# A change to a kernel

A Trainium2 kernel in raw Bass. Each change is traced through the code before it is run; then its result is given, and at the end why.

## The inputs

From the reference program:

~~~python
D_MODEL = 1024
BATCH = 1
SEQ = 1024
DEPTH = 2
N_A = max(1, DEPTH // 2)
N_B = DEPTH - N_A
D_CONV = D_MODEL
CONV_K = 3
N_HEADS = 16
HEAD_DIM = D_MODEL // N_HEADS
D_ATTN = N_HEADS * HEAD_DIM
Q_BLOCK = 128
EPS = 1e-6
DEPTH_2 = 1
CHUNK = 64
POOL_WINDOWS = (2, 4, 8, 16)
N_POOL_GROUPS = len(POOL_WINDOWS)
POOL_GROUP_DIM = D_MODEL // 8
POOL_DIM = N_POOL_GROUPS * POOL_GROUP_DIM
N_HEADS_2 = 8
HEAD_DIM_2 = D_MODEL // 16
V_HEAD_DIM = 2 * HEAD_DIM_2
QK_DIM = N_HEADS_2 * 2 * HEAD_DIM_2
V_DIM = N_HEADS_2 * V_HEAD_DIM
IN_DIM = POOL_DIM + 2 * QK_DIM + V_DIM
D_FF = 4 * D_MODEL
N_BRANCHES = 2
_drawn_inputs = setup_inputs
def setup_inputs(seed=0):
    out = dict(first_inputs(seed))
    for name, value in second_inputs(seed + 1).items():
        if name != "x":
            out[name + "_2"] = value
    return out
def setup_inputs(seed=0):
    import zlib
    import numpy as np
    out = dict(_drawn_inputs(seed))
    spreads = {}
    factors = {'a_mod_b': 3.24,
     'a_norm_g': 3.092,
     'kv_mod_b': 8.0,
     'kv_norm_g': 8.0,
     'b_mod_b': 7.354,
     'b_norm_g': 8.0,
     'g_k_2': 3.519,
     'g_sub_2': 2.973,
     'b_gate_2': 8.0,
     'pool_scale_2': 3.918}
    for name, (base, spread) in spreads.items():
        noise = np.random.default_rng([zlib.crc32(name.encode()), seed]).standard_normal(out[name].shape)
        drawn = base * np.exp(spread * noise) if base else spread * noise
        out[name] = __import__('jax').numpy.asarray(drawn.astype(out[name].dtype))
    for name, factor in factors.items():
        out[name] = (out[name] * factor).astype(out[name].dtype)
    return out
~~~

## The kernel

This version passes the check below. Parts that the changes do not touch are left out, as marked.

~~~python
from contextlib import ExitStack
import numpy as np
import concourse.bass as bass
from concourse import mybir
F32 = mybir.dt.float32
F32R = mybir.dt.float32r
ALU = mybir.AluOpType
ACT = mybir.ActivationFunctionType
AX_X = mybir.AxisListType.X
ds = bass.ds
P = 128
D = 1024
S = 1024
KT = D // P
ST = S // P
HALF = 512
DFF = 4 * D
FFQ = DFF // D
# ... lines 19 to 25 left out
C_BOUT = C_QZ + 2 * KT
C_POOL = C_BOUT + KT
# ... lines 28 to 36 left out
C_WO = C_AB + KT
C_FF = C_WO + KT
N_CHUNKS = C_FF + FFQ * 2 * KT
DOWN = FFQ * KT
UPS = DFF // (2 * P)
# ... lines 42 to 55 left out
PADW = 16
# ... lines 57 to 60 left out
USED = {}
_at = (1, 1, 1)
for _name, *_k in _USES:
    USED[_name] = _at
# ... lines 65 to 74 left out
class Links:
    def __init__(self, eng, sem):
        self.eng, self.sem, self.n = eng, sem, 0
# ... lines 78 to 80 left out
    def end(self, rounds):
# ... lines 82 to 102 left out
B_FIRST = ((0, 0, 0, 0, 0), (0, 4, 2, 0, 0), (0, 4, 2, 0, 0), (0, 4, 2, 0, 0),
           (0, 4, 2, 0, 0), (0, 9, 3, 0, 0), (0, 10, 2, 0, 4), (0, 18, 2, 0, 0))
B_FIRST_HALF = {4: 1, 6: 2, 7: 3}
# ... lines 106 to 111 stand in the diff
          (0, 6, 2, 0, 0), (0, 6, 2, 0, 0), (0, 6, 2, 0, 0), (0, 0, 0, 0, 0))
B_LAST_HALF = {3: 0, 6: 1}
NB = 2 * NG
# ... lines 115 to 124 left out
def block_kernel(nc, xt, cb, vecs, consts, mods, wst, out):
    with ExitStack() as ctx:
        def sem(name):
            return ctx.enter_context(nc.semaphore(name))
        at = [nc.sbuf_base]
        def place(name, cols, dt=F32, where=at):
# ... lines 131 to 135 left out
        X_AT = at[0]
        X = place("X", KT * S)
        at[0] = (at[0] + 127) // 128 * 128
        HH = place("HH", KT * S, F32R)
        HL_AT = at[0]
        HL = place("HL", KT * S, F32R)
        WR0 = place("WR0", D)
        WR0_AT = at[0] - 4 * D
        WH = [place(f"WH{i}", D, F32R) for i in range(2)]
        WH_AT = [at[0] - 8 * D, at[0] - 4 * D]
        WL = [place(f"WL{i}", D, F32R) for i in range(2)]
        WL_AT = [at[0] - 8 * D, at[0] - 4 * D]
        VEC = place("VEC", NV)
        at[0] = (at[0] + 127) // 128 * 128
        MOD_AT = at[0]
        MOD = place("MOD", N_MODS)
        COEF = place("COEF", 4 * KT + 32)
# ... lines 153 to 159 left out
        SM = place("SM", 16)
# ... lines 161 to 167 left out
        TMP, TMP_AT = [], []
# ... lines 169 to 178 left out
        XSQ = nc.alloc_sbuf_tensor_at("XSQ", [P, KT * S], F32, offset=HL_AT)
# ... lines 180 to 182 left out
        GH = place("GH", KT * S, F32R)
        GL = place("GL", KT * S, F32R)
# ... lines 185 to 204 left out
        XAT = (X_AT + 127) // 128 * 128
        def kt_at(base, k):
            return base + 4 * S * k
# ... lines 208 to 212 left out
        STG = {name: [nc.alloc_sbuf_tensor_at(f"STG{name}{i}", [P, S], F32, offset=at + 4 * S * n)
# ... lines 214 to 227 left out
        def at_bytes(name, offset, cols, dt=F32):
            return nc.alloc_sbuf_tensor_at(name, [P, cols], dt, offset=offset)
        U_RAW = [[kt_at(XAT, 4 * i + m) for m in range(2)] for i in range(2)]
        U_RAW = [[at_bytes(f"uRAW{i}{m}", a, D) for m, a in enumerate(pair)] for i, pair in enumerate(U_RAW)]
# ... lines 232 to 238 stand in the diff
        UC = [at_bytes(f"uC{i}", kt_at(XAT, 6 + i), S) for i in range(2)]
        UQ = [at_bytes(f"uQ{i}", TMP_AT[1 + 2 * i], S) for i in range(2)]
        r = [MOD_AT]
        dBD = place("dBD", P, F32, r)
        PS = ctx.enter_context(nc.psum_tensor("PS", [P, 8 * HALF], F32))
        PAIR = [PS[:, p * S:(p + 1) * S] for p in range(4)]
        OSUM = (S + HALF, 2 * S + HALF)
        OSUM_LAST = (2 * S, 2 * S + HALF)
        TB = 3 * S
        OB = 3 * S + HALF
        def scratch(name):
# ... lines 250 to 256 stand in the diff
        def turned_blocks(n, base=TB):
            return PS[:, base:base + n * P].rearrange("p (k q) -> p k q", q=P)
        def turn_bank(t, h, g):
# ... lines 260 to 267 left out
        def kt(t, i):
            return t[:, i * S:(i + 1) * S] if isinstance(i, int) else t[:, ds(i * S, S)]
# ... lines 270 to 273 left out
        def up_bank(i):
            return PS[:, U_BANK[i] * HALF:(U_BANK[i] + 1) * HALF]
        def right(i, kp, low=False, plain=False):
            t = (HLF, GLF)[kp // 2] if plain else ((HH, GH), (HL, GL))[low][kp // 2]
            return t[:, i * S + kp % 2 * HALF:i * S + (kp % 2 + 1) * HALF]
        def scaled_x(c):
            return kt(((HHF, HLF), (GHF, GLF))[c >= 6][c % 2], KT - 1)
        def scaled_half(kp, i, j):
            return scaled_x(2 * kp + i)[:, j * HALF:(j + 1) * HALF]
        P1C, U2 = (kt(GHF, KT - 1)[:, j * HALF:(j + 1) * HALF] for j in range(2))
# ... lines 284 to 297 stand in the diff
        ld_k = [sem(f"ld_k{i}") for i in range(KT)]
        ld_mod = [sem(f"ld_mod{i}") for i in range(2)]
        mod_done = sem("mod_done")
        ld_w1 = sem("ld_w1")
        sq_pair = sem("sq_pair")
        ld_w = sem("ld_w")
        w_hi = sem("w_hi")
        w_lo = sem("w_lo")
        chunk_done = sem("chunk_done")
        free = [sem(f"free{p}") for p in range(3)]
# ... lines 308 to 388 left out
        d_st = sem("d_st")
        ab_ld = [sem(f"ab_ld{i}") for i in range(2)]
        ab_m = sem("ab_m")
# ... lines 392 to 399 stand in the diff
        r_lo = sem("r_lo")
        wo_read = sem("wo_read")
        ss_half = sem("ss_half")
        ld_up = [sem(f"ld_up{i}") for i in range(2)]
        up_s = sem("up_s")
        up_hi = sem("up_hi")
        up_lo = sem("up_lo")
        up_p = sem("up_p")
        up_c = sem("up_c")
# ... lines 409 to 418 stand in the diff
        x_new = sem("x_new")
        block = ctx.enter_context(nc.Block())
        @block.sync
        def _(sp):
            def load_w(c, at=None):
                sp.wait_ge(w_lo, c)
                sp.dma_start(WR0[:, :], row(wst, c if at is None else at)).then_inc(ld_w, 16)
            def load_moved(c):
                if isinstance(c, int) and C_GA2 <= c < C_AB:
# ... lines 428 to 583 left out
            for n in range(KT):
# ... lines 585 to 587 left out
                if n < KT - 1:
                    load_w(C_AB + 3 + n)
                sp.dma_start(kt(X, n), x_d[n]).then_inc(ld_xr, 16)
            def load_up(n):
                for m in range(2):
# ... lines 593 to 677 stand in the diff
                for l, rr, a, z in ((lh, RH, start, False), (lh, RL, False, False), (ll, RH, False, stop)):
                    for q in (0, HALF):
                        last = pe.matmul(PS[:, dst0 + q:dst0 + q + HALF], l, rr[:, k * S + q:k * S + q + HALF],
                                         start=a, stop=z)
                return last
            def step(c, slot, pair, RH, RL, k, nk=KT, read=None):
                if k == 0:
                    pe.wait_ge(w_hi, c + 1)
                    pe.wait_ge(w_lo, c + 1)
# ... lines 687 to 1103 left out
            def up_pair(n):
                for i in range(7):
                    pe.wait_ge(up_hi, 7 * n + (i + 1))
                    pe.wait_ge(up_lo, 7 * n + (i + 1))
                    if i:
                        pe.wait_ge(up_e, 9 * (n - 1) + U_FREE[i])
                    else:
                        pe.wait_ge(up_c, n)
                    product(i, range(4)).then_inc(up_p, 1)
# ... lines 1113 to 1127 left out
            pe.wait_ge(r_lo, 21)
            for i in range(7):
                product(i, (2,))
                pe.wait_ge(r_lo, 21 + i + 1)
                product(i, (3,)).then_inc(up_p, 1)
                if i == 2:
                    pe.wait_ge(ss_half, 1)
                    half_squares(1)
            with pe.Fori(0, (UPS - 2) // 2) as i:
# ... lines 1137 to 1187 stand in the diff
            def split_w(c, slot):
                if isinstance(c, int) and c == 0:
                    act.wait_ge(ld_w, 16)
                else:
                    act.wait_ge(ld_w, 16 * c)
                    act.wait_ge(chunk_done, c)
                act.activation(WH[slot][:, :], WR0[:, :], ACT.Identity).then_inc(w_hi, 1)
# ... lines 1195 to 1206 left out
            def operand_hi(name, k, own):
# ... lines 1208 to 1210 left out
                src = STG[name][k % 4] if k < KT - 2 else own[k % 2]
# ... lines 1212 to 1217 left out
            for k in range(KT):
                act.wait_ge(ld_x[k // 2], 16)
                ins = act.activation(kt(XSQ, k), kt(X, k), ACT.Square)
# ... lines 1221 to 1232 left out
            def first_input(k):
# ... lines 1234 to 1237 left out
                if k == 3:
# ... lines 1239 to 1241 left out
                    for m in range(2):
                        ins = act.activation(SM[:, 12 + m:13 + m], PS[:, 3 * S + m * HALF:3 * S + m * HALF + 1], ACT.Identity)
# ... lines 1244 to 1610 left out
            def right_hi(kp, i):
                if i in R_TURN:
                    act.wait_ge(r_t, 4 * kp + R_TURN[i])
                    src = right(i, kp, plain=True)
                else:
                    act.wait_ge(r_g, 2 * kp + 1 + (i > 0))
                    src = scaled_half(kp, *((0, 0), (1, 0), None, None, (1, 1))[i])
                if kp == 2:
                    act.wait_ge(wo_read, i + 1)
                act.activation(right(i, kp), src, ACT.Identity).then_inc(r_hi, 1)
            def up_weights_hi(n, par, half, i, first=False):
                if i in U_SUM:
                    act.wait_ge(up_s, 4 * n + U_SUM[i])
                    act.activation(UH[i][:, :], ULF[i][:, :], ACT.Identity).then_inc(up_hi, 1)
                    return
                act.wait_ge(ld_up[par], 32 * half + 32)
# ... lines 1627 to 1633 stand in the diff
                act.activation(by_blocks(UH[i]), src, ACT.Identity).then_inc(up_hi, 1)
            for c in range(KT - 2):
                wait_new(c)
                if c in (2, 4):
                    act.wait_ge(r_lo, 7 * (c // 2))
# ... lines 1639 to 1662 left out
            def first_copy(n, first=False):
                act.wait_ge(up_p, 7 * n + 1)
                if first:
                    act.wait_ge(r_lo, 28)
                else:
                    act.wait_ge(up_e, 9 * (n - 1) + 2)
                act.activation(P1C, up_bank(0), ACT.Identity).then_inc(up_c, 1)
            def hidden(n, m, first=False):
# ... lines 1671 to 1681 stand in the diff
                for i in range(2 if first else 0, 5):
                    up_weights_hi(n + 1, par, half, i)
                hidden(n, 0, first)
                for i in range(5, 7):
                    up_weights_hi(n + 1, par, half, i)
                hidden(n, 1, first)
            act.wait_ge(ss, 5)
            act.activation(TP[:, 0:HALF], PS[:, 7 * HALF:8 * HALF], ACT.Ln, bias=EPSC[:, 0:1], scale=1.0 / D).then_inc(ss_half, 1)
# ... lines 1690 to 1693 left out
            act.activation(TP[:, HALF:S], PS[:, 7 * HALF:8 * HALF], ACT.Ln, bias=EPSC[:, 0:1], scale=1.0 / D).then_inc(ss_half, 1)
            act.wait_ge(ss_half, 2)
            act.activation(TP, TP, ACT.Exp, scale=-0.5).then_inc(rs, 1)
            up_pair(0, 1, 0, first=True)
            with act.Fori(0, (UPS - 2) // 2) as i:
# ... lines 1699 to 1722 stand in the diff
            def mul_mul(dst, src, scalar, other):
                return dve.scalar_tensor_tensor(out=dst, in0=src, scalar=scalar, in1=other, op0=ALU.mult, op1=ALU.mult)
            def mul_add(dst, src, scalar, other):
                return dve.scalar_tensor_tensor(out=dst, in0=src, scalar=scalar, in1=other, op0=ALU.mult, op1=ALU.add)
            def low(dst, value, high):
                return dve.tensor_tensor(dst, value, high.bitcast(F32), ALU.subtract)
            def add_square(n, acc, src):
# ... lines 1730 to 1733 left out
            def fill_lo(name, n_rs, scale, shift=None, before=None):
                for k in range(KT + 1):
# ... lines 1736 to 1743 left out
                    if k:
# ... lines 1745 to 1747 left out
                        if shift is None:
                            lo = dve.tensor_tensor(kt(HL, k - 1), tmp, hi, ALU.subtract)
                        else:
                            lo = dve.scalar_tensor_tensor(out=kt(HL, k - 1), in0=tmp, scalar=col(MOD, shift + k - 1),
                                                          in1=hi, op0=ALU.add, op1=ALU.subtract)
                        lo.then_inc(f_lo, 1)
            def operand_lo(name, k, own):
                dve.wait_ge(f_hi, FILL[name] + k + 1)
                src = STG[name][k % 4] if k < KT - 2 else own[k % 2]
                low(kt(HL, k), src[:, :], kt(HH, k)).then_inc(f_lo, 1)
            def coefficients(a, g, c, done=False):
                ins = dve.scalar_tensor_tensor(out=COEF[:, c:c + KT], in0=MOD[:, a:a + KT], scalar=1.0,
# ... lines 1760 to 2125 left out
            def add_new(c):
                at, _ = out_pair("wo", C_WO, c)
                dve.wait_ge(chunk_done, C_WO + c + 2)
                dve.tensor_tensor(kt(X, c), PAIR[at], kt(X, c), ALU.add).then_inc(free[at], 1)
            def turn_right(kp, i):
                if kp == 2:
                    dve.wait_ge(wo_read, i + 1)
                dst = right(i, kp, plain=True)
                if i == 2:
                    dve.wait_ge(r_g, 2 * kp + 1)
                    ins = dve.tensor_tensor(dst, scaled_half(kp, 0, 1), scaled_half(kp, 0, 0), ALU.subtract)
                elif i == 3:
                    dve.wait_ge(r_g, 2 * kp + 2)
                    dve.wait_ge(r_t, 4 * kp + 1)
                    ins = dve.tensor_tensor(dst, scaled_half(kp, 1, 1), right(2, kp, plain=True), ALU.subtract)
                elif i == 5:
                    ins = dve.tensor_tensor(dst, scaled_half(kp, 1, 1), scaled_half(kp, 0, 1), ALU.subtract)
                else:
                    dve.wait_ge(r_t, 4 * kp + 2)
                    ins = dve.tensor_tensor(dst, scaled_half(kp, 1, 0), right(3, kp, plain=True), ALU.subtract)
                ins.then_inc(r_t, 1)
            def right_lo(kp, i):
                dve.wait_ge(r_hi, 7 * kp + i + 1)
                dst = right(i, kp, True)
                src = right(i, kp, plain=True) if i in R_TURN else scaled_half(kp, *((0, 0), (1, 0), None, None, (1, 1))[i])
# ... lines 2151 to 2171 left out
                right_lo(2, i)
            for i in R_TURN:
                turn_right(3, i)
# ... lines 2175 to 2197 stand in the diff
                fill(0)
                dve.wait_ge(up_p, 7 * n + 4)
                dve.tensor_tensor(U2, up_bank(3), P1C, ALU.add).then_inc(up_e, 1)
                dve.wait_ge(up_e, e + 2)
                dve.tensor_tensor(UC[0][:, upper], up_bank(2), U2, ALU.add).then_inc(up_e, 1)
                fill(1)
                dve.wait_ge(up_p, 7 * n + 5)
                dve.wait_ge(up_e, e + 3)
                dve.tensor_tensor(UC[0][:, upper], up_bank(4), UC[0][:, upper], ALU.add).then_inc(up_e, 1)
                if first:
                    dve.wait_ge(rs, 4)
                dve.wait_ge(up_e, e + 4)
                relu_scaled(n, 0)
                fill(2)
                dve.wait_ge(up_p, 7 * n + 6)
                dve.tensor_tensor(U3, up_bank(5), U2, ALU.add).then_inc(up_e, 1)
                if not first:
                    dve.wait_ge(up_q, 2 * n)
                dve.wait_ge(up_e, e + 6)
                dve.tensor_tensor(UC[1][:, upper], up_bank(2), U3, ALU.add).then_inc(up_e, 1)
                fill(3)
                dve.wait_ge(up_p, 7 * n + 7)
                dve.tensor_tensor(UC[1][:, lower], up_bank(6), U3, ALU.add).then_inc(up_e, 1)
                dve.wait_ge(up_e, e + 8)
# ... lines 2222 to 2248 stand in the diff
                pool.wait_ge(w_hi, c + 1)
                pool.tensor_tensor(WL[slot][:, :], WR0[:, :], WH[slot][:, :].bitcast(F32), ALU.subtract).then_inc(w_lo, 1)
            split_w(0, 0)
            pool.wait_ge(w_hi, 2)
            pool.tensor_tensor(WL[1][:, :], WR1[:, :], WH[1][:, :].bitcast(F32), ALU.subtract).then_inc(w_lo, 1)
            last = C_QZ + 2
            split_w(2, 0)
            pool.wait_ge(w_hi, 4)
            pool.tensor_tensor(WL[1][:, :], WR3[:, :], WH[1][:, :].bitcast(F32), ALU.subtract).then_inc(w_lo, 1)
# ... lines 2258 to 2305 left out
            def up_weights(n, par, first=False):
                (a11, a12), (a21, a22) = [[alternate(raw, j) for j in range(2)] for raw in U_RAW[par]]
                def lo(i, src=None):
                    pool.wait_ge(up_hi, 7 * n + (i + 1))
                    pool.tensor_tensor(by_blocks(UL[i]), by_blocks(ULF[i]) if src is None else src,
                                       by_blocks(UH[i]).bitcast(F32), ALU.subtract).then_inc(up_lo, 1)
                def combine(i, one, two, op, back=None):
                    if not first:
                        pool.wait_ge(up_p, 7 * (n - 1) + (i + 1))
                    if back:
                        pool.wait_ge(up_s, 4 * n + back)
                    pool.tensor_tensor(by_blocks(ULF[i]), one, two, op).then_inc(up_s, 1)
# ... lines 2318 to 2326 left out
                if first:
                    pool.wait_ge(chunk_done, C_FF)
                combine(4, a12, s2, ALU.subtract, back=2)
                lo(3)
                combine(5, a11, a21, ALU.subtract)
                lo(4)
                lo(5)
                lo(6, a22)
            up_weights(0, 0, first=True)
            up_weights(1, 1)
# ... lines 2337 to 2350 stand in the diff
    a[:, :, :k // P] = w.reshape(k // P, P, n // P, P).transpose(2, 1, 0, 3)
    return a.reshape(n // P, P, D)
def _columns(v):
    return np.asarray(v).reshape(-1, P).T
def kernel(**inputs):
# ... lines 2356 to 2383 left out
    wst = np.stack(parts)
# ... lines 2385 to 2389 left out
    two = lambda v: np.concatenate([v, v])
    cols = {
# ... lines 2392 to 2420 left out
~~~

## The check

Each version is built for the chip and then run in the instruction-level simulator with its race detector on. The run must end, and the outputs must be finite and agree with the reference within bounds. A version can fail by a data race, a semaphore race, a deadlock, NaN or inf, wrong values, a read of memory that it has not written, or a refusal by the build. The simulator fills memory that was never written with NaN and refuses most reads of bytes that still belong to an earlier tile.

## Change 1, to the kernel above

~~~diff
--- before.py
+++ after.py
@@ -106,6 +106,9 @@
 U_BANK = (2, 3, 4, 5, 6, 0, 1)
 U_FREE = (0, 1, 7, 2, 4, 6, 8)
 U_SUM = {2: 1, 3: 2, 4: 3, 5: 4}
+R_STORED = (0, 1, 3, 4, 2, 5, 6)
+DOWNS = 2 * FFQ * KT // 2
+PASS = KT // 2
 R_TURN = {2: 1, 3: 2, 5: 3, 6: 4}
 B_HALF = {2: 0, 4: 1, 6: 2, 7: 3}
 B_LAST = ((0, 4, 2, 0, 0), (0, 4, 2, 0, 0), (0, 4, 2, 0, 0), (0, 4, 2, 0, 0),
@@ -232,7 +235,19 @@
         u_slots = (TMP_AT[0], kt_at(XAT, 2), kt_at(XAT, 3), WR0_AT, WH_AT[1], WL_AT[1], TMP_AT[2])
         UH = [at_bytes(f"uH{i}", a, HALF, F32R) for i, a in enumerate(u_slots)]
         UL = [at_bytes(f"uL{i}", a + 4 * HALF, HALF, F32R) for i, a in enumerate(u_slots)]
-        WL0F = at_bytes("WL0F", WL_AT[0], D)
+        UT = [at_bytes(f"uT{i}", a, S) for i, a in enumerate((WH_AT[0], WL_AT[0]))]
+        ext = [HL_AT - 4 * S, HL_AT + 4 * S * (KT - 1)]
+        D_RAW = [at_bytes(f"dRAW{i}", kt_at(XAT, i), S) for i in range(2)]
+        d_slots = [a + 4 * HALF * i for a in (*ext, kt_at(XAT, 4), kt_at(XAT, 5)) for i in range(2) if (a, i) != (ext[1], 1)]
+        DH = [at_bytes(f"dH{i}", a, HALF // 2, F32R) for i, a in enumerate(d_slots)]
+        DL = [at_bytes(f"dL{i}", a + 2 * HALF, HALF // 2, F32R) for i, a in enumerate(d_slots)]
+        DLF = [at_bytes(f"dLF{i}", a + 2 * HALF, HALF // 2) for i, a in enumerate(d_slots)]
+        d_sums = [a + 4 * HALF * i
+                  for a in (kt_at(XAT, 2), kt_at(XAT, 3), TMP_AT[0], WR0_AT, WH_AT[1], WL_AT[1], TMP_AT[2],
+                            kt_at(XAT, 6), kt_at(XAT, 7), TMP_AT[4] + 4 * PADW, TMP_AT[1], TMP_AT[3], WH_AT[0], WL_AT[0])
+                  for i in range(2)]
+        DM = [[at_bytes(f"dM{m}{i}", d_sums[7 * m + (i + 6) % 7 if m == 2 else 7 * m + i], HALF) for i in range(7)]
+              for m in range(PASS)]
         ULF = [at_bytes(f"uLF{i}", a + 4 * HALF, HALF) for i, a in enumerate(u_slots)]
         HHF, HLF, GHF, GLF = (at_bytes(n, a, KT * S) for n, a in
                               (("HHF", HL_AT - 4 * KT * S), ("HLF", HL_AT), ("GHF", GL_AT - 4 * KT * S), ("GLF", GL_AT)))
@@ -250,7 +265,7 @@
             return nc.dram_tensor(name, [KT, P, S], F32, kind="Internal").ap()
         k_hi, k_lo = (scratch(n) for n in ("k_hi", "k_lo"))
         x_f = scratch("x_f")
-        hid = nc.dram_tensor("hid", [DOWN, P, S], F32, kind="Internal").ap()
+        hid = nc.dram_tensor("hid", [UPS, 7, P, HALF], F32, kind="Internal").ap()
         v_t, y_b, m_p, g_a, y_d, x_b, x_d = (scratch(n) for n in ("v_t", "y_b", "m_p", "g_a", "y_d", "x_b", "x_d"))
         def at_blocks(t, r, lo, hi):
             return t[:, :].rearrange("p (k r q) -> p k r q", r=2, q=P)[:, lo:hi, r, :]
@@ -284,14 +299,13 @@
         U3 = kt(GLF, KT - 1)[:, 0:HALF]
         def alternate(t, j):
             return t[:, :].rearrange("p (k two q) -> p k two q", two=2, q=P)[:, :, j, :]
+        def down_block(par, n, j):
+            return D_RAW[par][:, n * HALF:(n + 1) * HALF].rearrange("p (k two q) -> p k two q", two=2, q=P)[:, :, j, :]
         def by_blocks(t):
             return t[:, :].rearrange("p (k q) -> p k q", q=P)
-        def A_TILE(at):
-            return HH, HL, HLF, at
-        def G_TILE(at):
-            return GH, GL, GLF, at
-        D_TILES = ((A_TILE(7), A_TILE(0), G_TILE(0), A_TILE(1), G_TILE(1), A_TILE(2), G_TILE(2), G_TILE(7)),
-                   tuple(tile(3 + n) for n in range(4) for tile in (A_TILE, G_TILE)))
+        def unit(e, i, plain=False, low=False):
+            t = (HLF, GLF)[e] if plain else ((HH, GH), (HL, GL))[low][e]
+            return kt(t, i)
         ld_c = sem("ld_c")
         ld_cb = sem("ld_cb")
         ld_x = [sem(f"ld_x{i}") for i in range(4)]
@@ -392,8 +406,11 @@
         ab_sg = sem("ab_sg")
         ga_late = [sem(f"ga_late{i}") for i in range(2)]
         gfe = sem("gfe")
-        st_xf = [sem(f"st_xf{i}") for i in range(4)]
-        ld_xf = sem("ld_xf")
+        xf_move = [sem(f"xf_move{i}") for i in range(4)]
+        up_t = sem("up_t")
+        st_t = sem("st_t")
+        dn_s = sem("dn_s")
+        dn_e = sem("dn_e")
         r_g = sem("r_g")
         r_t = sem("r_t")
         r_hi = sem("r_hi")
@@ -409,10 +426,7 @@
         up_e = sem("up_e")
         up_q = sem("up_q")
         st_h = [sem(f"st_h{i}") for i in range(2)]
-        dn_hi = sem("dn_hi")
-        dn_lo = sem("dn_lo")
-        end_half = sem("end_half")
-        end_res = sem("end_res")
+        dn_o = sem("dn_o")
         st_out = sem("st_out")
         st_x = sem("st_x")
         ld_xr = sem("ld_xr")
@@ -593,85 +607,82 @@
                     c = 2 * n + m
                     at = C_FF + c // KT * 2 * KT + c % KT
                     sp.dma_start(U_RAW[n % 2][m][:, :], wst[at]).then_inc(ld_up[n % 2], 16)
-            def load_down(n):
-                load_w(C_FF + n, C_FF + n // KT * 2 * KT + KT + n % KT)
-            def load_hidden(q, k):
-                _, _, raw, at = D_TILES[q % 2][k]
-                sp.dma_start(kt(raw, at), hid[KT * q + k]).then_inc(ld_k[k], 16)
+            def load_down(t):
+                e, m = t // PASS, t % PASS
+                for n in range(2):
+                    at = C_FF + e // 2 * 2 * KT + KT + 2 * m + n
+                    cols = slice(e % 2 * HALF, (e % 2 + 1) * HALF)
+                    sp.dma_start(D_RAW[t % 2][:, n * HALF:(n + 1) * HALF], wst[at][:, cols]).then_inc(ld_up[t % 2], 16)
+            def load_right(e, i):
+                sp.dma_start(unit(e % 2, i, plain=True).rearrange("p (k c) -> p k c", c=HALF),
+                             hid[2 * e:2 * e + 2, R_STORED[i]].rearrange("k p c -> p k c")).then_inc(ld_k[i], 16)
+            def load_sums(m):
+                for i, c, h in ((1, 2 * m, 0), (4, 2 * m, 1), (6, 2 * m + 1, 0), (5, 2 * m + 1, 1)):
+                    sp.dma_start(DM[m][i][:, :], x_f[c][:, h * HALF:(h + 1) * HALF]).then_inc(xf_move[m], 16)
+            def store_halves(n):
+                sp.wait_ge(up_q, 2 * n + 1)
+                sp.dma_start(hid[n, 0], UQ[0][:, 0:HALF]).then_inc(st_h[0], 16)
+                sp.wait_ge(up_q, 2 * n + 2)
+                sp.dma_start(hid[n, 1:3].rearrange("j p c -> p j c"),
+                             UQ[1][:, :].rearrange("p (j c) -> p j c", c=HALF)).then_inc(st_h[1], 16)
+            def store_turned(n):
+                for i in range(2):
+                    sp.wait_ge(up_t, 4 * n + 2 * i + 2)
+                    sp.dma_start(hid[n, 3 + 2 * i:5 + 2 * i].rearrange("j p c -> p j c"),
+                                 UT[i][:, :].rearrange("p (j c) -> p j c", c=HALF)).then_inc(st_t, 16)
             for c in range(KT):
                 if c < KT - 2:
                     load_w(C_WO + 2 + c)
                 at, n = out_pair("wo", C_WO, c)
                 sp.wait_ge(free[at], USED["wo"][at] + n + 1)
-                sp.dma_start(x_f[c], kt(X, c)).then_inc(st_xf[c // 2], 16)
+                sp.dma_start(x_f[c], kt(X, c)).then_inc(xf_move[c // 2], 16)
                 if c in (2, 6):
-                    sp.wait_ge(st_xf[c // 2 - 1], 32)
+                    sp.wait_ge(xf_move[c // 2 - 1], 32)
                     sp.wait_ge(sq, SQ["wo"] + c)
                     load_up(c // 4)
             for n in range(UPS - 1):
                 if n < UPS - 2:
                     sp.wait_ge(up_lo, 7 * (n + 1))
                     load_up(n + 2)
-                for m in range(2):
-                    sp.wait_ge(up_q, 2 * n + m + 1)
-                    sp.dma_start(hid[2 * n + m], UQ[m][:, :]).then_inc(st_h[m], 16)
-            for m in range(2):
-                sp.wait_ge(st_h[m], 16 * (UPS - 1))
-            sp.wait_ge(w_lo, C_FF)
-            sp.wait_ge(chunk_done, C_FF + 1)
-            sp.dma_start(WL0F[:, :], wst[C_FF + KT]).then_inc(ld_w, 16)
+                if n:
+                    store_turned(n - 1)
+                store_halves(n)
             sp.wait_ge(up_lo, 7 * (UPS - 1))
-            sp.wait_ge(ld_w, 16 * C_FF)
-            sp.dma_start(U_RAW[0][0][:, :], wst[C_FF + KT + 1]).then_inc(ld_w, 16)
-            load_hidden(0, 0)
+            load_down(0)
+            load_down(1)
             end = 7 * (UPS - 1)
             sp.wait_ge(up_p, end + 1)
-            load_hidden(0, 1)
-            load_hidden(0, 2)
-            sp.wait_ge(up_p, end + 2)
-            load_hidden(0, 3)
-            load_hidden(0, 4)
-            sp.wait_ge(up_p, end + 3)
-            load_hidden(0, 5)
-            load_hidden(0, 6)
-            sp.wait_ge(up_p, end + 4)
-            sp.wait_ge(ld_w, 16 * (C_FF + 1))
-            sp.dma_start(WR0[:, :], wst[C_FF + KT + 2]).then_inc(ld_w, 16)
-            sp.wait_ge(st_xf[3], 32)
-            sp.wait_ge(up_lo, 7 * UPS)
-            sp.wait_ge(up_q, 2 * UPS - 1)
-            sp.dma_start(hid[2 * UPS - 2], UQ[0][:, :]).then_inc(st_h[0], 16)
-            sp.wait_ge(up_e, 9 * UPS - 1)
-            load_hidden(0, 7)
-            sp.wait_ge(up_q, 2 * UPS)
-            sp.dma_start(hid[2 * UPS - 1], UQ[1][:, :]).then_inc(st_h[1], 16)
-            sp.wait_ge(up_p, 7 * UPS)
-            sp.wait_ge(w_lo, C_FF + 2)
-            for k in range(KT):
-                sp.dma_start(kt(X, k), x_f[k]).then_inc(ld_xf, 16)
+            load_right(0, 0)
+            store_turned(UPS - 2)
+            for i in range(1, 4):
+                sp.wait_ge(up_p, end + i + 1)
+                load_right(0, i)
+            load_sums(0)
+            for i in range(4, 7):
+                sp.wait_ge(up_p, end + i + 1)
+                load_right(0, i)
+            store_halves(UPS - 1)
+            load_sums(1)
             for m in range(2):
                 sp.wait_ge(st_h[m], 16 * UPS)
-            for n in range(DOWN - KT):
-                q = n // KT
-                if n:
-                    load_down(n + 2)
-                if n % KT == 0 and q:
-                    sp.wait_ge(chunk_done, C_FF + KT * q + 1)
-                load_hidden(q + 1, n % KT)
-            def wait_residual(k):
-                n = DOWN - KT + k
-                s = (C_FF + n) % 2
-                sp.wait_ge(free[s], n // 2 + (USED["ff"][s] + 1))
-            for n in range(DOWN - KT, DOWN - 2):
-                load_down(n + 2)
-            for k in range(KT - 1):
-                wait_residual(k)
-                sp.dma_start(out[k], kt(X, k)).then_inc(st_out, 16)
-            sp.wait_ge(end_res, 1)
-            sp.dma_start(out[KT - 1][:, 0:HALF], kt(X, KT - 1)[:, 0:HALF]).then_inc(st_out, 16)
-            wait_residual(KT - 1)
-            sp.dma_start(out[KT - 1][:, HALF:S], kt(X, KT - 1)[:, HALF:S]).then_inc(st_out, 16)
-            sp.wait_ge(st_out, 16 * KT + 16)
+            store_turned(UPS - 1)
+            load_sums(2)
+            sp.wait_ge(st_t, 32 * UPS)
+            load_sums(3)
+            for t in range(DOWNS):
+                e, m = t // PASS, t % PASS
+                if t < DOWNS - 2:
+                    sp.wait_ge(up_lo, 7 * (UPS + t + 1))
+                    load_down(t + 2)
+                if m == 0 and e < DOWNS // PASS - 1:
+                    sp.wait_ge(up_p, 7 * (UPS + t))
+                    for i in range(7):
+                        load_right(e + 1, i)
+                if e == DOWNS // PASS - 1:
+                    for n, (i, c, h) in enumerate(((1, 0, 0), (4, 0, 1), (5, 1, 1), (6, 1, 0))):
+                        sp.wait_ge(dn_o, 4 * m + n + 1)
+                        sp.dma_start(out[2 * m + c][:, h * HALF:(h + 1) * HALF], DM[m][i][:, :]).then_inc(st_out, 16)
+            sp.wait_ge(st_out, 16 * 2 * KT)
         @block.tensor
         def _(pe):
             def mm3(dst0, lh, ll, RH, RL, k, start, stop):
@@ -1137,51 +1148,33 @@
                 for m in range(2):
                     up_pair(2 * i + (1 + m))
             up_pair(UPS - 1)
-            u = USED["ff"]
-            def down_step(c, slot, pair, q, k):
-                high, low, _, at = D_TILES[q % 2][k]
-                if k == 0:
-                    pe.wait_ge(w_hi, c + 1)
-                    pe.wait_ge(w_lo, c + 1)
-                b = slice(k * P, (k + 1) * P)
-                last = mm3(pair * S, WH[slot][:, b], WL[slot][:, b], high, low, at, k == 0, k == KT - 1)
-                if k == KT - 1:
-                    last.then_inc(chunk_done, 1)
-            def half_step(slot, pair, q, h, k):
-                high, low, _, at = D_TILES[q % 2][k]
-                b, c0 = slice(k * P, (k + 1) * P), h * HALF
-                for n, (l, rr) in enumerate(((WH, high), (WH, low), (WL, high))):
-                    last = pe.matmul(PS[:, pair * S + c0:pair * S + c0 + HALF], l[slot][:, b],
-                                     rr[:, at * S + c0:at * S + c0 + HALF], start=k == 0 and n == 0, stop=k == KT - 1 and n == 2)
+            def down_product(i, e):
+                for kp in range(2):
+                    w = slice(kp * P, (kp + 1) * P)
+                    for n, (l, low) in enumerate(((DH, False), (DH, True), (DL, False))):
+                        last = pe.matmul(up_bank(i), l[i][:, w], right(i, kp + 2 * e, low),
+                                         start=kp == 0 and n == 0, stop=kp == 1 and n == 2)
                 return last
-            def down_pair(q, i, ms=(0, 1), first=False):
-                for m in ms:
-                    s = (C_FF + m) % 2
-                    slot = m
-                    c = 2 * i + (C_FF + KT * q + m)
-                    if first and q == 0:
-                        pe.wait_ge(up_e, 9 * (UPS - 1) + (8 if m else 1))
+            def down_pass(first_t, units, e, first=False):
+                for m in range(PASS):
+                    t = first_t + m
+                    for i in range(7):
+                        pe.wait_ge(up_hi, 7 * t + (7 * UPS + i + 1))
+                        pe.wait_ge(up_lo, 7 * t + (7 * UPS + i + 1))
                         if m == 0:
+                            pe.wait_ge(r_lo, units + (i + 1))
+                        if not (first and m == 0):
+                            pe.wait_ge(dn_e, 7 * t + (i - 6))
+                        elif i:
+                            pe.wait_ge(up_e, 9 * (UPS - 1) + U_FREE[i])
+                        else:
                             pe.wait_ge(up_c, UPS)
-                    pe.wait_ge(free[s], i + (KT // 2 * q + u[s]))
-                    for k in range(KT):
-                        if first and m == 0:
-                            pe.wait_ge(dn_lo, KT * q + k + 1)
-                        down_step(c, slot, s, q, k)
-            for q in range(FFQ):
-                down_pair(q, 0, first=True)
-                with pe.Fori(1, KT // 2 - (q == FFQ - 1)) as i:
-                    down_pair(q, i)
-            q = FFQ - 1
-            down_pair(q, KT // 2 - 1, (0,))
-            c, s = C_FF + DOWN - 1, (C_FF + 1) % 2
-            pe.wait_ge(free[s], u[s] + DOWN // 2 - 1)
-            pe.wait_ge(w_hi, c + 1)
-            pe.wait_ge(w_lo, c + 1)
-            for h in range(2):
-                for k in range(KT):
-                    last = half_step(1, s, q, h, k)
-                last.then_inc(chunk_done if h else end_half, 1)
+                        down_product(i, e).then_inc(up_p, 1)
+            down_pass(0, 28, 0, first=True)
+            with pe.Fori(0, DOWNS // PASS // 2 - 1) as i:
+                down_pass(2 * PASS * i + PASS, 14 * i + 35, 1)
+                down_pass(2 * PASS * i + 2 * PASS, 14 * i + 42, 0)
+            down_pass(DOWNS - PASS, 28 + 7 * (DOWNS // PASS - 1), 1)
         @block.scalar
         def _(act):
             links = Links(act, act_link)
@@ -1627,7 +1620,7 @@
                 if not first:
                     act.wait_ge(up_p, 7 * (n - 1) + (i + 1))
                 elif i == 1:
-                    act.wait_ge(st_xf[1], 32)
+                    act.wait_ge(xf_move[1], 32)
                 elif i == 6:
                     act.wait_ge(sq_added, SQ["wo"] + KT - 1)
                 src = alternate(U_RAW[par][1 if i == 6 else 0], 1 if i else 0)
@@ -1671,11 +1664,25 @@
                 act.wait_ge(up_e, 9 * n + (5 + 4 * m))
                 if not first:
                     act.wait_ge(st_h[m], 16 * n)
+                    act.wait_ge(up_t, 4 * n)
                 act.activation(UQ[m][:, :], UC[m][:, :], ACT.Square).then_inc(up_q, 1)
-            def hidden_hi(q, k):
-                high, _, raw, at = D_TILES[q % 2][k]
-                act.wait_ge(ld_k[k], 32 + 16 * (q + 1))
-                act.activation(kt(high, at), kt(raw, at), ACT.Identity).then_inc(dn_hi, 1)
+            def unit_hi(loads, e, i):
+                act.wait_ge(ld_k[i], loads)
+                act.activation(unit(e, i), unit(e, i, plain=True), ACT.Identity).then_inc(r_hi, 1)
+            def down_weights_hi(t, par, half, i):
+                if i in (2, 5):
+                    act.wait_ge(dn_s, 2 * t + (1 if i == 2 else 2))
+                elif i in (3, 4):
+                    act.wait_ge(up_s, 2 * t + (4 * UPS + i - 2))
+                else:
+                    act.wait_ge(ld_up[par], 32 * half + (16 * UPS + 32))
+                    if isinstance(t, int) and t == 0:
+                        act.wait_ge(up_lo, 7 * UPS)
+                    else:
+                        act.wait_ge(up_p, 7 * t + (7 * UPS + i - 6))
+                src = DLF[i][:, :] if i in U_SUM else down_block(par, 1 if i == 6 else 0, 1 if i else 0)
+                dst = DH[i][:, :] if i in U_SUM else by_blocks(DH[i])
+                act.activation(dst, src, ACT.Identity).then_inc(up_hi, 1)
             def up_pair(n, par, half, first=False):
                 if not first:
                     first_copy(n)
@@ -1699,24 +1706,35 @@
                 for m in range(2):
                     up_pair(2 * i + (1 + m), m, i + 1)
             first_copy(UPS - 1)
-            act.wait_ge(ld_w, 16 * C_FF)
-            act.activation(WH[0][:, :], WL0F[:, :], ACT.Identity).then_inc(w_hi, 1)
-            for k in range(5):
-                hidden_hi(0, k)
+            for i in range(3):
+                down_weights_hi(0, 0, 0, i)
+            unit_hi(48, 0, 0)
+            unit_hi(48, 0, 1)
+            for i in range(3, 5):
+                down_weights_hi(0, 0, 0, i)
             hidden(UPS - 1, 0)
-            hidden_hi(0, 5)
-            hidden_hi(0, 6)
-            act.wait_ge(ld_w, 16 * (C_FF + 1))
-            act.wait_ge(up_p, 7 * (UPS - 1) + 5)
-            act.activation(WH[1][:, :], U_RAW[0][0][:, :], ACT.Identity).then_inc(w_hi, 1)
+            unit_hi(48, 0, 2)
+            unit_hi(48, 0, 3)
+            for i in range(5, 7):
+                down_weights_hi(0, 0, 0, i)
+            unit_hi(48, 0, 4)
             hidden(UPS - 1, 1)
-            hidden_hi(0, 7)
-            for n in range(DOWN):
-                q = n // KT
-                if n < DOWN - 2:
-                    split_w(C_FF + n + 2, n % 2)
-                if q < FFQ - 1:
-                    hidden_hi(q + 1, n % KT)
+            unit_hi(48, 0, 5)
+            unit_hi(48, 0, 6)
+            def down_pass(t, half, loads, e, last=False):
+                for m in range(PASS):
+                    if not last:
+                        for i in ((0, 1), (2, 3), (4, 5), (6,))[m]:
+                            unit_hi(loads, 1 - e, i)
+                    if last and m == PASS - 1:
+                        return
+                    for i in range(7):
+                        down_weights_hi(t + (m + 1), (m + 1) % 2, half + (m + 1) // 2, i)
+            down_pass(0, 0, 64, 0)
+            with act.Fori(0, DOWNS // PASS // 2 - 1) as i:
+                down_pass(2 * PASS * i + PASS, 4 * i + 2, 32 * i + 80, 1)
+                down_pass(2 * PASS * i + 2 * PASS, 4 * i + 4, 32 * i + 96, 0)
+            down_pass(DOWNS - PASS, (DOWNS - PASS) // 2, 0, 1, last=True)
         @block.vector
         def _(dve):
             links = Links(dve, dve_link)
@@ -2175,23 +2193,52 @@
             square_added(KT - 1)
             for i in range(7):
                 right_lo(3, i)
-            def hidden_lo(q, k):
-                high, lo, raw, at = D_TILES[q % 2][k]
-                dve.wait_ge(dn_hi, KT * q + k + 1)
-                low(kt(lo, at), kt(raw, at), kt(high, at)).then_inc(dn_lo, 1)
+            def unit_lo(done, e, i):
+                dve.wait_ge(r_hi, done + (i + 1))
+                low(unit(e, i, low=True), unit(e, i, plain=True), unit(e, i)).then_inc(r_lo, 1)
+            def turn_hidden(n, first=False):
+                lower, upper = slice(0, HALF), slice(HALF, S)
+                dve.wait_ge(up_q, 2 * n + 2)
+                if not first:
+                    dve.wait_ge(st_t, 32 * n)
+                dve.tensor_tensor(UT[0][:, lower], UQ[0][:, upper], UQ[0][:, lower], ALU.subtract).then_inc(up_t, 1)
+                dve.wait_ge(up_t, 4 * n + 1)
+                dve.tensor_tensor(UT[0][:, upper], UQ[1][:, upper], UT[0][:, lower], ALU.subtract).then_inc(up_t, 1)
+                dve.tensor_tensor(UT[1][:, lower], UQ[1][:, upper], UQ[0][:, upper], ALU.subtract).then_inc(up_t, 1)
+                dve.wait_ge(up_t, 4 * n + 2)
+                dve.tensor_tensor(UT[1][:, upper], UQ[1][:, lower], UT[0][:, upper], ALU.subtract).then_inc(up_t, 1)
+            def down_sum(t, par, half, i, first=False):
+                if first:
+                    dve.wait_ge(up_lo, 7 * UPS)
+                else:
+                    dve.wait_ge(up_p, 7 * t + (7 * UPS + i - 6))
+                if i == 2:
+                    dve.wait_ge(ld_up[par], 32 * half + (16 * UPS + 32))
+                    one, two, op = down_block(par, 1, 0), down_block(par, 1, 1), ALU.add
+                else:
+                    one, two, op = down_block(par, 0, 0), down_block(par, 1, 0), ALU.subtract
+                dve.tensor_tensor(by_blocks(DLF[i]), one, two, op).then_inc(dn_s, 1)
             def relu_scaled(n, m):
                 dve.scalar_tensor_tensor(out=UC[m][:, :], in0=UC[m][:, :], scalar=0.0, in1=TP,
                                          op0=ALU.max, op1=ALU.mult).then_inc(up_e, 1)
-            def up_pair(n, first=False, between=()):
+            def up_pair(n, first=False, second=False, last=False):
                 def fill(at):
-                    for k in (between[at] if between else ()):
-                        hidden_lo(0, k)
+                    if at == 0 and not first:
+                        turn_hidden(n - 1, first=second)
+                    if not last:
+                        return
+                    if at == 0:
+                        down_sum(0, 0, 0, 2, first=True)
+                    if at == 1:
+                        down_sum(0, 0, 0, 5, first=True)
+                    for i in ((), (0, 1), (), (2, 3), (4, 5, 6))[at]:
+                        unit_lo(28, 0, i)
                 e = 9 * n
                 lower, upper = slice(0, HALF), slice(HALF, S)
                 dve.wait_ge(up_p, 7 * n + 2)
                 dve.wait_ge(up_c, n + 1)
                 if first:
-                    dve.wait_ge(st_xf[3], 32)
+                    dve.wait_ge(xf_move[3], 32)
                 else:
                     dve.wait_ge(up_q, 2 * n - 1)
                 dve.tensor_tensor(UC[0][:, lower], up_bank(1), P1C, ALU.add).then_inc(up_e, 1)
@@ -2222,27 +2269,72 @@
                 relu_scaled(n, 1)
                 fill(4)
             up_pair(0, first=True)
-            with dve.Fori(0, (UPS - 2) // 2) as i:
+            up_pair(1, second=True)
+            with dve.Fori(1, (UPS - 2) // 2) as i:
                 for m in range(2):
                     up_pair(2 * i + (1 + m))
-            up_pair(UPS - 1, between=((0,), (1, 2), (3, 4), (5,), (6, 7)))
-            dve.wait_ge(ld_xf, 16 * KT)
-            for n in range(DOWN - 1):
-                s = (C_FF + n) % 2
-                dve.wait_ge(chunk_done, C_FF + n + 2)
-                x = kt(X, n % KT)
-                dve.tensor_tensor(x, PAIR[s], x, ALU.add).then_inc(free[s], 1)
-                if n < DOWN - KT:
-                    hidden_lo(n // KT + 1, n % KT)
-            s = (C_FF + 1) % 2
-            for h in range(2):
-                b = slice(h * HALF, (h + 1) * HALF)
-                x = kt(X, KT - 1)[:, b]
-                if h == 0:
-                    dve.wait_ge(end_half, 1)
+            up_pair(UPS - 2)
+            up_pair(UPS - 1, last=True)
+            def down_add(t, m, i, first=False):
+                dve.wait_ge(up_p, 7 * t + (7 * UPS + i + 1))
+                if first and i in (0, 2, 3):
+                    ins = dve.tensor_copy(DM[m][i][:, :], up_bank(i))
                 else:
-                    dve.wait_ge(chunk_done, C_FF + DOWN + 1)
-                dve.tensor_tensor(x, PAIR[s][:, b], x, ALU.add).then_inc(free[s] if h else end_res, 1)
+                    ins = dve.tensor_tensor(DM[m][i][:, :], up_bank(i), DM[m][i][:, :], ALU.add)
+                ins.then_inc(dn_e, 1)
+            def down_pass(t, half, done, e, first=False):
+                for m in range(PASS):
+                    if first:
+                        dve.wait_ge(xf_move[m], 96)
+                        if m > 1:
+                            dve.wait_ge(up_t, 4 * UPS)
+                        if m == 3:
+                            dve.wait_ge(st_t, 32 * UPS)
+                        links(dve.tensor_tensor(DM[m][6][:, :], DM[m][6][:, :], DM[m][5][:, :], ALU.subtract))
+                    else:
+                        dve.wait_ge(dn_e, 7 * (t + m) - 21)
+                    for i in range(3):
+                        down_add(t + m, m, i, first)
+                    down_sum(t + (m + 1), (m + 1) % 2, half + (m + 1) // 2, 2)
+                    for i in range(3, 6):
+                        down_add(t + m, m, i, first)
+                    down_sum(t + (m + 1), (m + 1) % 2, half + (m + 1) // 2, 5)
+                    for i in ((0, 1), (2, 3), (4, 5), (6,))[m]:
+                        unit_lo(done, 1 - e, i)
+                    down_add(t + m, m, 6, first)
+                    if first and m == 0:
+                        turn_hidden(UPS - 1)
+            down_pass(0, 0, 35, 0, first=True)
+            with dve.Fori(0, DOWNS // PASS // 2 - 1) as i:
+                down_pass(2 * PASS * i + PASS, 4 * i + 2, 14 * i + 42, 1)
+                down_pass(2 * PASS * i + 2 * PASS, 4 * i + 4, 14 * i + 49, 0)
+            dve.wait_ge(dn_e, 7 * (DOWNS - PASS))
+            for m in range(PASS):
+                t = DOWNS - PASS + m
+                a = [x[:, :] for x in DM[m]]
+                def add(i):
+                    down_add(t, m, i)
+                    dve.wait_ge(dn_e, 7 * t + i + 1)
+                def both(dst, one, two):
+                    return dve.tensor_tensor(dst, one, two, ALU.add)
+                add(0)
+                add(1)
+                both(a[1], a[0], a[1]).then_inc(dn_o, 1)
+                add(2)
+                if m < PASS - 1:
+                    down_sum(t + 1, (m + 1) % 2, (t + 1) // 2, 2)
+                add(3)
+                links(both(a[0], a[0], a[3]))
+                links(both(a[3], a[0], a[2]))
+                add(4)
+                both(a[4], a[4], a[3]).then_inc(dn_o, 1)
+                add(5)
+                links(both(a[0], a[0], a[5]))
+                if m < PASS - 1:
+                    down_sum(t + 1, (m + 1) % 2, (t + 1) // 2, 5)
+                both(a[5], a[0], a[2]).then_inc(dn_o, 1)
+                add(6)
+                both(a[6], a[6], a[0]).then_inc(dn_o, 1)
         @block.gpsimd
         def _(pool):
             def split_w(c, slot):
@@ -2337,14 +2429,36 @@
             with pool.Fori(0, (UPS - 2) // 2) as i:
                 for m in range(2):
                     up_weights(2 * i + (2 + m), m)
-            pool.wait_ge(w_hi, C_FF + 1)
-            pool.tensor_tensor(WL[0][:, :], WL0F[:, :], WH[0][:, :].bitcast(F32), ALU.subtract).then_inc(w_lo, 1)
-            pool.wait_ge(w_hi, C_FF + 2)
-            pool.wait_ge(up_p, 7 * (UPS - 1) + 6)
-            pool.tensor_tensor(WL[1][:, :], U_RAW[0][0][:, :], WH[1][:, :].bitcast(F32), ALU.subtract).then_inc(w_lo, 1)
-            with pool.Fori(1, DOWN // 2) as i:
+            def down_weights(t, par):
+                (a11, a12), (_, a22) = [[down_block(par, n, j) for j in range(2)] for n in range(2)]
+                def lo(i, src=None):
+                    pool.wait_ge(up_hi, 7 * t + (7 * UPS + i + 1))
+                    pool.tensor_tensor(by_blocks(DL[i]), by_blocks(DLF[i]) if src is None else src,
+                                       by_blocks(DH[i]).bitcast(F32), ALU.subtract).then_inc(up_lo, 1)
+                def combine(i, one, two):
+                    if isinstance(t, int) and t == 0:
+                        pool.wait_ge(up_lo, 7 * UPS)
+                    else:
+                        pool.wait_ge(up_p, 7 * t + (7 * UPS + i - 6))
+                    if i == 3:
+                        pool.wait_ge(dn_s, 2 * t + 1)
+                    else:
+                        pool.wait_ge(up_s, 2 * t + (4 * UPS + 1))
+                    pool.tensor_tensor(by_blocks(DLF[i]), one, two, ALU.subtract).then_inc(up_s, 1)
+                lo(0, a11)
+                lo(1, a12)
+                combine(3, by_blocks(DLF[2]), a11)
+                lo(2)
+                combine(4, a12, by_blocks(DLF[3]))
+                lo(3)
+                lo(4)
+                lo(5)
+                lo(6, a22)
+            down_weights(0, 0)
+            down_weights(1, 1)
+            with pool.Fori(1, DOWNS // 2) as i:
                 for m in range(2):
-                    split_w(2 * i + (C_FF + m), m)
+                    down_weights(2 * i + m, m)
 def _chunks(w):
     k, n = w.shape
     a = np.zeros((n // P, P, KT, P), w.dtype)
~~~

### Trace

1. The hunks in order.
 - Constants: `R_STORED`, `DOWNS = 2*4*8//2 = 32`, `PASS = 4`.
 - Buffers: `WL0F` goes. `UT` (WH0, WL0), `D_RAW` (X tiles 0, 1), `DH/DL/DLF` (tile 7 of HH and HL, X tiles 4, 5) and 28 half-tile sums `DM` arrive.
 - DRAM: `hid` becomes `[16, 7, P, 512]`.
 - Helpers: `down_block` and `unit` replace `D_TILES`.
 - Semaphores: `xf_move`, `up_t`, `st_t`, `dn_s`, `dn_e`, `dn_o` arrive; `st_xf`, `ld_xf`, `dn_hi`, `dn_lo`, `end_half`, `end_res` go.
 - SP: new loads and stores for the down product.
 - PE: seven products per step into `up_bank(i)`, counted on `up_p`.
 - ACT: `unit_hi`, `down_weights_hi`, an extra `up_t` wait in `hidden`.
 - DVE: `unit_lo`, `turn_hidden`, `down_sum`, `down_add`, final combination.
 - Pool: `down_weights`.

2. Algebra. Does the seven-product form give the right sums? B11 = UQ0 lower, B12 = UQ0 upper, B21 and B22 from UQ1. Stored planes: 0 B11, 1 B21, 2 B22, 3 T1 = B12-B11, 4 T2 = B22-T1, 5 T3 = B22-B12, 6 B21-T2. `R_STORED = (0, 1, 3, 4, 2, 5, 6)` gives units B11, B21, T1, T2, B22, T3, B21-T2. Weights are A11, A12, S1 = A21+A22, S2 = S1-A11, S4 = A12-S2, S3 = A11-A21, A22. The ending forms C11 = a0+a1, C12 = a4+(a0+a3+a2), C22 = (a0+a3+a5)+a2, C21 = a6+(a0+a3+a5). The residual in a5 leaks into C21, and the line subtracting `DM[m][5]` from `DM[m][6]` cancels it. The algebra holds.

3. Sizes. `DH` is 256 columns (1024 bytes) and `DL` starts 1024 bytes later, so one slot is 2048 bytes. `d_slots` lists 4*2-1 = 7 slots. `d_sums` lists 14*2 = 28 = 4*7. Units use tiles 0 to 6 of HH, HL, GH, GL, so tile 7 is not shared with them. No new address range is allocated beyond existing tiles in the printed lines; TMP4's extent is left out.

4. `D_RAW` load. `load_down(0)` and `load_down(1)` follow `up_lo >= 7*15 = 105`. Up steps 0 to 14 are then split; U_RAW[0] (X tiles 0, 1) was last used by step 14, while step 15 uses X tiles 4, 5. The `ld_up` count is 16*16 = 256 per parity after the up phase, and the new wait `32*half + (16*UPS + 32)` starts at 288, two DMAs more. Closed.

5. Down weights at t = 0. Slots 3 to 6 lie in X tiles 4, 5, still U_RAW[1]. ACT waits `up_lo, 7*UPS` = 112, as do `combine` and the first `down_sum`. Closed.

6. Sums over old operands. `load_sums(0)` writes X2 upper, TMP0 and WR0 lower, which held UL1, UH0/UL0 and UH3. It stands after `up_p >= 105+4`, so products 0 to 3 of step 15 are done. `load_sums(1)` touches WH1, WL1 and TMP2 (operands 4 to 6) after `up_p >= 112`. `load_sums(2)` writes UC tiles and TP after `st_h` reaches 256 on both. `load_sums(3)` writes TMP3, WH0, WL0 after `st_t >= 512`. All four wait as needed. `xf_move[m]` counts 32 from stores and 64 from loads, so 96 is exact.

7. Up phase with turned halves. DVE in `up_pair(15)` runs `turn_hidden(14)`, which needs `up_q >= 30` and `st_t >= 448`; SP has issued `store_turned(13)` in trip 14. No block. After this `up_t` = 60.

8. Transition on ACT and DVE. ACT needs `dn_s >= 1` for weight 2, given by `fill(0)`; `dn_s >= 2` for weight 5, given by `fill(1)`. Units 0, 1 come before `fill(1)` needs them; units 2, 3 follow `hidden(15, 0)`, whose `up_e` comes before `fill(2)`; units 4 to 6 meet `fill(4)`. `load_right(0, i)` runs up to i = 6 after `up_p` 112. Then `r_hi` = 28+7 = 35 and every `ld_k[i]` for i < 7 is 48. No block so far.

9. SP after that, in order: `store_halves(UPS - 1)`, `load_sums(1)`, the `st_h` waits, then `store_turned(UPS - 1)`. The last begins with `sp.wait_ge(up_t, 4 * n + 2 * i + 2)` = 62. Only 60 have been counted, so SP needs `turn_hidden(15)`. Where is it issued? Its only call is the end of DVE's first `down_pass`, m = 0: `if first and m == 0: turn_hidden(UPS - 1)`.

10. What does DVE meet before that call? `xf_move[0] >= 96` is met by `load_sums(0)`. `down_add(0, 0, 0..2)` needs `up_p` 113 to 115, which PE gives from t = 0 weights and r_lo 29 to 31. `down_sum(1, 1, 0, 2)` needs `ld_up[1] >= 288`, loaded early. Adds 3 to 5 and the second `down_sum` go the same way. Next comes `for i in ((0, 1), ...)[m]: unit_lo(done, 1 - e, i)` with done = 35, e = 0: `dve.wait_ge(r_hi, 36)`.

11. Who makes `r_hi` 36? ACT's `down_pass(0, 0, 64, 0)`, first instruction `unit_hi(64, 1, 0)`, which waits `ld_k[0] >= 64`. `ld_k[0]` is 48 after `load_right(0, 0)`; the 48 agrees with the old `32 + 16 * (q + 1)` for q = 0. The next increment is `load_right(1, 0)`.

12. Where is `load_right(1, 0)`? Its only site is the SP loop at t = 0, `if m == 0 and e < DOWNS // PASS - 1: ... load_right(e + 1, i)`. That stands after `store_turned(UPS - 1)`, `load_sums(2)`, `st_t >= 512` and `load_sums(3)`. Could any other queue issue it? No printed line does, and SP runs its instructions in order, so a blocked wait holds everything behind it.

13. The cycle is therefore:
 - SP holds at `up_t >= 62`, waiting for DVE's `turn_hidden(15)`.
 - DVE holds at `r_hi >= 36`, ahead of `turn_hidden(15)` in its in-order stream.
 - ACT holds at `ld_k[0] >= 64`.
 - The DMA for that stands behind SP's wait.

 Is it a matter of timing? No: none of the three waits can be met by another increment. `up_t` is incremented only in `turn_hidden`, the unit counts are exact, and `ld_k[0]` has one more source. The data for unit 1 (`hid[2:4]`) was stored long before, so the hold comes from order alone.

14. Remaining places. PE and Pool would run on to t = 1 and stop for want of `up_hi`, since ACT issues weight splits for t = 1 behind the blocked `unit_hi`. The later passes have no turned store in the way: `load_right(e + 1, ·)` waits `up_p` 7*(16+t), the previous pass's last product, and the closing `dn_o` count of four per m matches the four stores. These do not matter once step 13 holds.

15. Weighing. Steps 2 to 8 found no fault before the first down step. Step 13 is a wait cycle of SP, DVE and ACT met on every schedule. The forecast is that the run stops in the first down step, with no output written.

Verdict before the run: it deadlocks (chance of passing: 3 in 100).

### Result

The version deadlocked.

~~~text
DeadlockException: Deadlock detected!
simulate(): machine quiescent with 30 timeline(s) still parked — deadlock:
  core 0 I-11331: parked on SemWait { wait: SyncWait { sync_type: semaphore, id: 241, ant_name: Some("up_e"), wait_mode: sem_ge_reg, wait_value: None, wait_reg: Some("Activation_tmp_11327") }, receive_overhead_ns: 4 }
  core 0 I-14250: parked on SemWait { wait: SyncWait { sync_type: semaphore, id: 239, ant_name: Some("up_p"), wait_mode: sem_ge_reg, wait_value: None, wait_reg: Some("DVE_tmp_14246") }, receive_overhead_ns: 11 }
  core 0 I-15804: parked on SemWait { wait: SyncWait { sync_type: semaphore, id: 237, ant_name: Some("up_hi"), wait_mode: sem_ge_reg, wait_value: None, wait_reg: Some("Pool_tmp_15801") }, receive_overhead_ns: 35 }
  core 0 I-7499: parked on SemWait { wait: SyncWait { sync_type: semaphore, id: 241, ant_name: Some("up_e"), wait_mode: sem_ge_reg, wait_value: None, wait_reg: Some("PE_tmp_7496") }, receive_overhead_ns: 29 }
[cut]
~~~

## Trying a fix

The printed part of the message, cut after four engines, stops in the up loops, before step 13. Change 1 made DVE call `up_pair(1, second=True)` and start `Fori(1, ...)`, but kept `2 * i + (1 + m)`: DVE runs 0, 1, 3, skips 2, and later repeats 14. After step 1, `up_e` is 18. DVE waits `up_p >= 23`; PE has given 22 and waits `up_e >= 19` for step 3's second product; ACT's `hidden(2, 0)` waits `up_e >= 23`; Pool waits for ACT's `up_hi`. The index must be `2 * i + m`, giving 2 to 13. Step 13's cycle lies behind this: `turn_hidden(UPS - 1)` must precede `unit_lo`'s `r_hi >= 36`. Directly after the last `up_pair` its inputs are already complete, so that place adds no dependence on SP's later loads.

~~~diff
--- before.py
+++ after.py
@@ -2273,7 +2273,8 @@
             with dve.Fori(1, (UPS - 2) // 2) as i:
                 for m in range(2):
-                    up_pair(2 * i + (1 + m))
+                    up_pair(2 * i + m)
             up_pair(UPS - 2)
             up_pair(UPS - 1, last=True)
+            turn_hidden(UPS - 1)
             def down_add(t, m, i, first=False):
                 dve.wait_ge(up_p, 7 * t + (7 * UPS + i + 1))
@@ -2303,6 +2304,4 @@
                         unit_lo(done, 1 - e, i)
                     down_add(t + m, m, 6, first)
-                    if first and m == 0:
-                        turn_hidden(UPS - 1)
             down_pass(0, 0, 35, 0, first=True)
             with dve.Fori(0, DOWNS // PASS // 2 - 1) as i:
~~~

DVE now visits 0 to 15 once each, so `up_e` reaches 144 and `up_t` 60 before the last turn. That turn needs `up_q >= 32` and `st_t >= 480`, both supplied without any unit 1 load, and raises `up_t` to 64; SP then reaches `load_right(1, 0)`. The counts of later passes agree on recount. The risk is a race or an overlap in the down phase, which no run has reached, or in left-out placements such as TMP4's extent. Chance of passing: 77 in 100.

The patched version passed the check.

The pass confirms that the two edits together cure both faults. Neither was run alone, and the patched version was not run on a chip. The cause's "its inputs are already complete" passes over `st_t >= 480`: `store_turned(14)` is issued by then, but no wait before the turn is on that count; the turn's own wait is. The turn now precedes the first down additions; ahead of the first `unit_lo` in `down_pass` would also break the cycle.

## Why change 1 failed

Each queue issues in order, and a `wait_ge` that the increments already issued do not meet is met only by increments that some queue still issues. The rule comes from the code. Before the change `Fori(0, ...)` with `2 * i + (1 + m)` gave steps 1 to 14, and no DVE turn stood between SP's stores and its next loads. The second fault's rule: a wait must not stand ahead of the work that releases it through another queue. A chip would hang as well; the Trainium skill's page "Debugging Trainium Hangs" lists unsatisfiable semaphore waits as a cause.

The trace in hindsight. Right outcome, wrong cause: no step ran DVE's up loop, though its bounds are printed. Step 7's "No block" and "`up_t` = 60" are false: DVE stops at step 3, after `turn_hidden(0)` alone, so `up_t` is 4. Step 8's "No block so far", step 14's "PE and Pool would run on to t = 1" and step 15's "found no fault before the first down step" fall with it; PE stops in up step 3. Step 9's "Only 60 have been counted", step 13's claim that `hid[2:4]` "was stored long before" and step 15's forecast of a stop in the first down step are false for the same reason. Step 15's "met on every schedule" is false, since step 13's cycle is not reached. That cycle does follow from the printed code and would block once the loop is mended; alone it was not run. The patched version has neither fault.

To carry over. When a change peels a trip off one engine's loop, list the step numbers each engine then issues, first to last, and check that the counts on the shared semaphores still match before tracing later phases.
